# A change to a kernel

A Trainium2 kernel in raw Bass. Each change is traced through the code before it is run; then its result is given, and at the end why.

## The inputs

From the reference program:

~~~python
D_MODEL = 2048
BATCH = 1
SEQ = 256
DEPTH = 1
DEC_BATCH = 8
DEC_SEQ = 1
PAST_LEN = 256
PAGE_SIZE = 128
N_META = 16
SB_HEADS = 16
SB_HEAD_DIM = 64
D_ATTN = SB_HEADS * SB_HEAD_DIM
SB_SCALE = SB_HEAD_DIM ** -0.5
SB_BIAS_INIT = -7.0
Q_BLOCK = 128
D_CONV = D_MODEL // 2
CONV_WIDTH = 31
PEER_HEADS = 8
PEER_N_KEYS = 128
PEER_N_EXPERTS = PEER_N_KEYS * PEER_N_KEYS
PEER_QUERY_DIM = 256
PEER_HALF = PEER_QUERY_DIM // 2
PEER_TOPK = 16
PEER_TOKEN_CHUNK = 128
IN_COLS = 3 * D_ATTN + 2 * D_CONV + 2 * D_MODEL
SPLITS = (D_ATTN, 2 * D_ATTN, 3 * D_ATTN, 3 * D_ATTN + 2 * D_CONV, 3 * D_ATTN + 2 * D_CONV + D_MODEL)
RMS_EPS = 1e-6
LN_EPS = 1e-5
kernel_name = "hybrid_stickbreak_conformer_peer_step"
_drawn_inputs = setup_inputs
def setup_inputs(seed: int = 0) -> dict:
    key = jax.random.key(seed)
    ks = jax.random.split(key, 24)
    n_pages = PAST_LEN // PAGE_SIZE
    n_used = DEC_BATCH * n_pages
    n_pool = n_used + (n_used + 3) // 4
    f32 = jnp.float32
    def nrm(k, shape, scale):
        return jax.random.normal(k, shape, f32) * scale
    page_table = jax.random.permutation(ks[0], n_pool)[:n_used].reshape(DEC_BATCH, n_pages).astype(jnp.int32)
    return {
        'x_prompt': nrm(ks[1], (BATCH, SEQ, D_MODEL), 1.0),
        'x_sample': nrm(ks[2], (DEC_BATCH, DEC_SEQ, D_MODEL), 1.0),
        'cache_k': nrm(ks[3], (DEPTH, n_pool, PAGE_SIZE, SB_HEADS, SB_HEAD_DIM), 1.0),
        'cache_v': nrm(ks[4], (DEPTH, n_pool, PAGE_SIZE, SB_HEADS, SB_HEAD_DIM), 1.0),
        'state_conv': nrm(ks[5], (DEPTH, DEC_BATCH, CONV_WIDTH - 1, D_CONV), 0.5),
        'page_table': page_table,
        'meta_tokens': nrm(ks[6], (N_META, D_MODEL), 1.0),
        'norm_mix_g': 1.0 + nrm(ks[7], (DEPTH, D_MODEL), 0.02),
        'w_in': nrm(ks[8], (DEPTH, D_MODEL, IN_COLS), D_MODEL ** -0.5),
        'sb_bias': SB_BIAS_INIT + nrm(ks[22], (DEPTH, SB_HEADS), 0.1),
        'w_dw': nrm(ks[9], (DEPTH, CONV_WIDTH, D_CONV), CONV_WIDTH ** -0.5),
        'b_dw': nrm(ks[10], (DEPTH, D_CONV), 0.02),
        'conv_ln_g': 1.0 + nrm(ks[11], (DEPTH, D_CONV), 0.02),
        'conv_ln_b': nrm(ks[12], (DEPTH, D_CONV), 0.02),
        'w_branch_attn': nrm(ks[13], (DEPTH, D_ATTN, D_MODEL), D_ATTN ** -0.5),
        'w_branch_conv': nrm(ks[14], (DEPTH, D_CONV, D_MODEL), D_CONV ** -0.5),
        'w_out': nrm(ks[15], (DEPTH, D_MODEL, D_MODEL), D_MODEL ** -0.5),
        'norm_ffn_g': 1.0 + nrm(ks[16], (DEPTH, D_MODEL), 0.02),
        'w_query': nrm(ks[17], (DEPTH, D_MODEL, PEER_HEADS * PEER_QUERY_DIM), D_MODEL ** -0.5),
        'sub_keys': nrm(ks[18], (DEPTH, 2, PEER_N_KEYS, PEER_HALF), PEER_HALF ** -0.5),
        'expert_u': nrm(ks[19], (DEPTH, PEER_N_EXPERTS, D_MODEL), D_MODEL ** -0.5),
        'expert_v': nrm(ks[20], (DEPTH, PEER_N_EXPERTS, D_MODEL), 0.5 * PEER_HEADS ** -0.5),
        'norm_final_g': 1.0 + nrm(ks[21], (D_MODEL,), 0.02),
    }
def setup_inputs(seed=0):
    import zlib
    import numpy as np
    out = dict(_drawn_inputs(seed))
    spreads = {}
    factors = {'cache_k': 3.058,
     'cache_v': 2.873,
     'sb_bias': 8.0,
     'b_dw': 3.749,
     'conv_ln_g': 4.952,
     'conv_ln_b': 5.439,
     'w_branch_attn': 2.854,
     'norm_ffn_g': 4.301,
     'norm_final_g': 2.759}
    for name, (base, spread) in spreads.items():
        noise = np.random.default_rng([zlib.crc32(name.encode()), seed]).standard_normal(out[name].shape)
        drawn = base * np.exp(spread * noise) if base else spread * noise
        out[name] = __import__('jax').numpy.asarray(drawn.astype(out[name].dtype))
    for name, factor in factors.items():
        out[name] = (out[name] * factor).astype(out[name].dtype)
    return out
~~~

## The kernel

This version passes the check below. Parts that the changes do not touch are left out, as marked.

~~~python
from contextlib import ExitStack
import concourse.bass as bass
from concourse import mybir
F32 = mybir.dt.float32
F32R = mybir.dt.float32r
U32 = mybir.dt.uint32
I32 = mybir.dt.int32
ACT = mybir.ActivationFunctionType
ALU = mybir.AluOpType
AX_X = mybir.AxisListType.X
P = 128
D = 2048
KD = D // P
SEQ, DEC, META = 256, 8, 16
LIVE = SEQ + DEC
NT = LIVE + META
HEADS, HD = 16, 64
DA = HEADS * HD
KA = DA // P
# ... lines 20 to 22 left out
PAGES = 2
# ... lines 24 to 54 left out
def program(nc, ctx, weights, xT, gains, u_tiles, expert_v, v_rows, cache_k, cache_v, stateT, page_table, sb_bias,
          w_dwT, conv_vecs, sub_keysT, yT, kvT, conv_p, conv_s):
    at = {}
    base = 16512
    def place(name, offset, shape, dt=F32):
        size = 4
        for n in shape[1:]:
            size *= n
        t = nc.alloc_sbuf_tensor_at(name, shape, dt, offset=base + offset)
        at[name] = -(-(offset + size) // 32) * 32
        return t
# ... lines 66 to 68 left out
    ident = place("ident", at["lo3"], [P, P])
    ones = place("ones", at["ident"], [P, P])
    iota = place("iota", at["ones"], [P, P])
    gain = place("gain", at["iota"], [P, 3, KD])
    bias = place("bias", at["gain"], [P, HEADS])
    eps = place("eps", at["bias"], [P, 2])
    pages = place("pages", at["eps"], [P, DEC * PAGES], I32)
    page_f = place("page_f", at["pages"], [P, DEC * PAGES])
    part = place("part", at["page_f"], [P, 2])
    rows = place("rows", at["part"], [P, DEC * PAGES], I32)
    neg_tri = place("neg_tri", at["rows"], [P, P])
# ... lines 80 to 85 left out
    total = place("total", at["rows"], [P, LIVE])
    widx = place("widx", at["rows"], [P, RT, PH, PK], I32)
    ust = [place(f"ust{b}", at["total"] + 4 * TG * b, [P, TG]) for b in range(2)]
    wsum = place("wsum", at["ust1"], [P, RT, 1, PK])
    sums = place("sums", at["wsum"], [P, 2, TT, PH])
# ... lines 91 to 93 left out
    same = place("same", at["gu"], [P, TG])
    poff = place("poff", at["same"], [P, 3])
    assert at["poff"] <= early
    X = 38400
    assert early <= X
# ... lines 99 to 103 left out
    attn = place("attn", at["yc"], [P, KA, LIVE])
    qkv = place("qkv", at["attn"], [P, 3 * KA, NT])
    work = place("work", at["qkv"], [P, 4, NT])
# ... lines 107 to 112 left out
    cv = place("cv", at["h_lo"], [P, KC, PADC + META + SEQ])
# ... lines 114 to 118 left out
    qb = [place("qb0", X, [P, DA]), place("qb1", X + 11 * 1056, [P, DA])]
    prod = place("prod", at["qb0"], [P, DA])
    q8 = place("q8", at["qb0"], [DEC, DA])
    zd = place("zd", X + 8 * 1056, [P, DEC, PAGES, HEADS])
    ed = place("ed", at["zd"], [P, DEC, PAGES, HEADS])
    sd = place("sd", at["ed"], [P, DEC, PAGES, HEADS])
    assert at["sd"] <= X + 11 * 1056 and at["qb1"] <= X + 16 * 1056
    ring = place("ring", X + 16 * 1056, [P, 4, DA])
    assert at["ring"] <= Y
    GH = 4
    ZW, ZM = GH * 384, 256
    z = place("z", Y, [P, ZW + ZM])
    e = place("e", at["z"], [P, ZW + ZM])
    vn = place("vn", at["e"], [P, 2, 2, P])
    vb = place("vb", at["vn"], [GH * META, 2, P])
    assert at["vb"] <= at["x"]
    sp_hi = place("sp_hi", at["stn"], [P, ZW + ZM], F32R)
    kvbd = place("kvbd", at["sp_hi"], [P, 2 * KA, GH * META])
    selb = place("selb", at["kvbd"], [P, 7 * META])
    tri16 = place("tri16", at["selb"], [GH * META, GH * META])
# ... lines 139 to 147 stand in the diff
    tri16_r = place("tri16_r", at["selb_r"], [GH * META, GH * META], F32R)
    zeros = place("zeros", at["tri16_r"], [P, TD])
    assert at["zeros"] <= 212800
# ... lines 151 to 158 stand in the diff
    mx = [place("mx_hi", QK + 33792, [P, KD, LIVE], F32R), place("mx_lo", QK + 50688, [P, KD, LIVE], F32R)]
    t2 = place("t2", at["mx_lo"], [P, 2, LIVE])
    W2 = Y + 110592
    work2 = place("work2", W2, [P, 4, LIVE])
# ... lines 163 to 172 left out
    assert at["gat2"] <= at["scratch"]
# ... lines 174 to 194 left out
    assert Y + 4 * offs[0] <= W2
    gsel = carve(4 * PH * PK).rearrange("p (q t k) -> p q t k", q=2, t=2)
    SPARE_PAIR = spare // TD // 2
    assert offs[0] <= NK * LIVE
# ... lines 199 to 202 left out
    assert at["gidx"] <= 212800
    x2 = place("x2", X, [P, KD, LIVE])
    whl = [place(f"whl{s}", (at["scratch"], at["W"])[s], [P, 2, 2, TD], F32R) for s in range(2)]
    assert at["whl0"] <= at["chosen"] and 3 * (at["whl1"] - at["W"]) <= at["wld"] - at["W"]
# ... lines 207 to 209 left out
    assert at["half_sum"] <= at["fin_r"]
    gat = [place(f"gat{b}", at["fin_r"] + 4096 * b, [P, HALF * P]) for b in range(2)]
    assert at["gat1"] <= Y
    gat.append(gat2)
    ps = ctx.enter_context(nc.psum_tensor("ps", [P, 8, 512], F32))
# ... lines 215 to 219 left out
    q_dram = nc.dram_tensor("q_spill", [DEC, DA], F32, kind="Internal").ap()
# ... lines 221 to 265 left out
    def pe_tile(pe, i, b, rhs, n, bank=None):
# ... lines 267 to 312 left out
    def norm_scaled(src, slots, s, j, g, rs, n):
        nc.vector.scalar_tensor_tensor(out=slots[:, s, 0:n], in0=src[:, j, 0:n],
                                       scalar=gain[:, g, j:j + 1] if isinstance(j, int) else gain[:, g, bass.ds(j, 1)],
# ... lines 316 to 336 left out
    page_in = [sem(f"page_in{s}") for s in range(4)]
    page_used, zd_done, q_tr, q8_done = sem("page_used"), sem("zd_done"), sem("q_tr"), sem("q8_done")
    q_out_dram, pick_done, epad_zero = sem("q_out_dram"), sem("pick_done"), sem("epad_zero")
    qb_in = [sem("qb_in0"), sem("qb_in1")]
    vm_ready, dec_out = sem("vm_ready"), sem("dec_out")
# ... lines 342 to 348 left out
    t_added, a_ready, o_ready, o_done = sem("t_added"), sem("a_ready"), sem("o_ready"), sem("o_done")
    act_go, pe_go, dve_go = sem("act_go"), sem("pe_go"), sem("dve_go")
    NG = HEADS // GH
    NP = DEC * PAGES
# ... lines 353 to 359 left out
    PAIR_SOFT = PAIR_K + DEC
    PAIR_PAGES = PAIR_SOFT + 2
# ... lines 362 to 369 left out
        both = [fresh.pop(0)]
# ... lines 371 to 385 left out
    assert sum(TAPS_IN) >= TAPS_LEFT and len(STATE_AT) == KC
    ZCOLS = [slice(0, (ZW + ZM) // 2), slice((ZW + ZM) // 2, ZW + ZM)]
# ... lines 388 to 400 left out
    with nc.Block() as block:
        @block.sync
        def _(sp):
# ... lines 404 to 423 left out
            sp.dma_start(kvT.rearrange("(j p) t -> p j t", p=P), qkv[:, KA:3 * KA, :]).then_inc(kv_done, 16)
            stream(PAIR_V + 2, PAIR_GLU + 2)
            sp.wait_ge(conv_done, 3 * KC)
            sp.dma_start(conv_p.rearrange("(j p) t -> p j t", p=P), cv[:, :, META + SEQ:]).then_inc(kv_done, 16)
# ... lines 428 to 433 left out
        def _(pool):
# ... lines 435 to 440 left out
            nc.gpsimd.memset(ident[:], 0.0).then_inc(const_ready, 1)
# ... lines 442 to 448 left out
            nc.gpsimd.affine_select(out=ident[:], in_=ident[:], compare_op=ALU.not_equal, fill=1.0, base=0,
# ... lines 450 to 457 left out
                           allow_small_or_imprecise_dtypes=True).then_inc(const_ready, 1)
            nc.gpsimd.iota(part[:], pattern=[[0, 2]], base=0, channel_multiplier=1,
                           allow_small_or_imprecise_dtypes=True).then_inc(part_ready, 1)
            pool.wait_ge(rows_ready, 1)
# ... lines 462 to 471 stand in the diff
                page(n)
            pool.wait_ge(const_ready, 10 + KC)
            nc.gpsimd.memset(kvbd[:], 0.0).then_inc(bd_made, 1)
            nc.gpsimd.memset(selb[:], 0.0).then_inc(bd_made, 1)
            nc.gpsimd.memset(m16[:], 1.0).then_inc(bd_made, 1)
            nc.gpsimd.memset(z[:, ZW:ZW + ZM], 0.0).then_inc(bd_ready, 1)
            nc.gpsimd.memset(epad[:], 0.0).then_inc(epad_zero, 1)
            nc.gpsimd.affine_select(out=tri16[:].rearrange("p (a b) -> p a b", a=GH),
                                    in_=neg_tri[0:GH * META, 0:GH * META].rearrange("p (a b) -> p a b", a=GH),
                                    compare_op=ALU.is_ge, fill=0.0, base=META - 1, pattern=[[META, GH], [0, META]],
                                    channel_multiplier=-1).then_inc(bd_ready, 1)
            pool.wait_ge(bd_made, 3)
            nc.gpsimd.memset(selb[:, 3 * META:4 * META], -1.0).then_inc(bd_ready, 1)
            nc.gpsimd.affine_select(out=m16[:], in_=m16[:], compare_op=ALU.is_ge, fill=0.0, base=0,
                                    pattern=[[-META, GH]], channel_multiplier=1).then_inc(bd_made, 1)
            pool.wait_ge(bd_made, 4)
            nc.gpsimd.affine_select(out=m16[:], in_=m16[:], compare_op=ALU.is_ge, fill=0.0, base=META - 1,
                                    pattern=[[META, GH]], channel_multiplier=-1).then_inc(bd_ready, 1)
# ... lines 490 to 494 left out
            for n in range(4, NP + 4):
                pool.wait_ge(page_used, n - 3)
                page(n)
                if n % 2 and n < NP:
# ... lines 499 to 501 left out
            for n in range(4):
                pool.wait_ge(page_in[n], 16 * 5)
            for r in range(2):
                for odd in range(2):
                    c = 2 * META * odd + META * r
                    pool.wait_ge(bd_ready, 4 + 2 * r + odd)
                    nc.gpsimd.tensor_copy(
                        kvbd[HD * r:HD * r + HD].rearrange("p (j o) c -> p j o c", o=2)[:, :, odd, c:c + META],
                        qkv[HD * r:HD * r + HD, KA:3 * KA].rearrange("p (j o) t -> p j o t", o=2)[:, :, odd, LIVE:NT])\
                        .then_inc(bd_ready, 1)
            pool.wait_ge(bd_ready, 8)
            for n in range(NP + 4, 2 * NP):
                pool.wait_ge(page_used, n // 4 * 4)
# ... lines 515 to 519 left out
        def _(act):
# ... lines 521 to 533 left out
            def copy_out(b):
                def f(i):
                    nc.scalar.copy(qkv[:, 2 * i + b, :], ps[:, b, 0:NT]).then_inc(tile_free[b], 1)
# ... lines 537 to 557 left out
            def keep_z(g):
                act.wait_ge(z_ready, 2 * (g + 1))
                for i in (0, 2, 1, 3):
                    nc.scalar.activation(main_of(z, i), main_bank(i), ACT.Identity,
                                         bias=bias[:, GH * g + i:GH * g + i + 1]).then_inc(z_kept, 1)
                act.wait_ge(last_ready, 2 * (g + 1))
                for i in (0, 2, 1, 3):
                    nc.scalar.activation(last_of(z, i), last_bank(i), ACT.Identity,
                                         bias=bias[:, GH * g + i:GH * g + i + 1]).then_inc(z_kept, 1)
# ... lines 567 to 592 left out
            for i in range(PAIR_V, PAIR_GLU):
                for r in range(4):
                    split_hi(act, 8 * i, AHEAD + r)
                    if i == PAIR_SOFT and r == 3:
                        act.wait_ge(d_vec, 1)
                        nc.scalar.activation(ed[:], zd[:], ACT.Abs).then_inc(d_act, 1)
                tile_done(act, i, 0)
                glu_gate(i)
                for r in range(4):
# ... lines 602 to 606 left out
                        act.wait_ge(d_act, 2)
                        nc.scalar.activation(ed[:], ed[:], ACT.Ln, bias=1.0).then_inc(d_act, 1)
                    if i == PAIR_PAGES and r == 0:
                        act.wait_ge(epad_zero, 1)
# ... lines 611 to 619 stand in the diff
                hi_one(t, 0)
                keep_z(g)
                hi_one(t, 1)
                abs_z(g)
# ... lines 624 to 639 left out
                nc.scalar.copy(sp_hi[:], e[:]).then_inc(sp_parts, 1)
# ... lines 641 to 654 left out
                if g == NG - 1:
# ... lines 656 to 658 left out
                    act.wait_ge(o_done, 3)
                    act.wait_ge(d_vec, 3)
                    nc.scalar.copy(at_p[0][:, 0:KA // 2], attn[:, 0:KA // 2]).then_inc(at_hi, 1)
# ... lines 662 to 664 left out
                if g == NG - 1:
                    act.wait_ge(o_done, NG + 1)
                    nc.scalar.copy(at_p[0][:, KA // 2:KA], attn[:, KA // 2:KA]).then_inc(at_hi, 1)
                out(t + 7)
        @block.tensor
        def _(pe):
            pe.sem_inc(o_done, 1)
# ... lines 672 to 691 left out
            for j in range(KA):
                m = pe.transpose(ps[0:DEC, 2 + j // 4, P * (j % 4):P * (j % 4) + P], qkv[:, j, SEQ:LIVE], ident[:])
# ... lines 694 to 699 left out
            def head(g, i):
                r, j = HD * (i % 2), 2 * g + i // 2
                return qkv[r:r + HD, j], qkv[r:r + HD, KA + j]
            def values(g):
                pe.wait_ge(o_done, g + 1)
                for blk in range(2):
                    for j in range(2):
                        m = pe.transpose(ps[:, 5, P * (2 * blk + j):P * (2 * blk + j) + P], qkv[:, 2 * KA + 2 * g + j, P * blk:P * blk + P],
                                         ident[:])
                m.then_inc(vt_ready, 1)
                for j in range(2):
                    pe.transpose(ps[0:GH * META, 7, ZM + P * j:ZM + P * j + P], kvbd[:, KA + 2 * g + j, :],
                                 ident[:])
            def scores(g):
                for i in range(GH):
                    q, k = head(g, i)
                    m = pe.matmul(main_bank(i), k[:, 0:P], q[:, 0:SEQ], start=True, stop=True)
# ... lines 717 to 720 left out
                for i in range(GH):
                    q, k = head(g, i)
                    m = pe.matmul(last_bank(i), k[:, P:SEQ], q[:, P:SEQ], start=True, stop=True)
# ... lines 724 to 731 stand in the diff
                pe.wait_ge(sp_parts, 3 * (g + 1))
                for b in range(2):
                    o = ps[:, 2 + b, :]
# ... lines 735 to 741 left out
                for n in range(2):
                    m = pe.matmul(ps[:, 4, :], neg_tri_r[:], parts[n][:, 1024:ZW], start=n == 0, stop=n == 1)
                m.then_inc(t_ready, 1)
                o = ps[0:GH * META, 7, 0:ZM]
                for n in range(2):
                    pe.matmul(o, tri16_r[:], parts[n][0:GH * META, ZW:], start=n == 0, stop=False)
                for i in range(GH):
                    mine = selb_r[:, META * (3 - i):META * (7 - i)]
                    for n in range(2):
                        pe.matmul(o, mine, main_of(parts[n], i), start=False, stop=False)
                    for n in range(2):
                        m = pe.matmul(o[:, P:256], mine, last_of(parts[n], i), start=False,
                                      stop=i == GH - 1 and n == 1)
                m.then_inc(tm_ready, 1)
            def outputs(g):
# ... lines 757 to 764 stand in the diff
                        pe.matmul(o, vn[:, 0, j, HD * r:HD * r + HD], main_of(e, i), start=False,
                                  stop=False, skip_group_check=True)
                        m = pe.matmul(o[:, P:256], vn[:, 1, j, HD * r:HD * r + HD], last_of(e, i),
                                      start=False, stop=True, skip_group_check=True)
                m.then_inc(o_ready, 1)
            def suffix_decode():
                pe.wait_ge(d_vec, 2)
                pe.matmul(ps[:, 6, 0:256], neg_tri[:], sd[:], start=True, stop=False)
                pe.matmul(ps[:, 6, 0:256].rearrange("p (b g h) -> p b g h", b=DEC, g=PAGES)[:, :, 0, :], neg_ones[:],
                          sd[:, :, 1, :], start=False, stop=True).then_inc(d_pe, 1)
            def page_outputs(q):
                for s in range(4):
# ... lines 777 to 791 stand in the diff
                    pe.wait_ge(tile_free[b], i + 1)
                    pe_tile(pe, i, b, h, NT)
                if i == PAIR_PAGES - 1:
                    suffix_decode()
                if i == PAIR_PAGES:
# ... lines 797 to 805 stand in the diff
            for t in range(GATE_TILES):
                gate_tile(t)
                if t in T_AFTER:
                    suffix_sums(T_AFTER.index(t))
# ... lines 810 to 817 left out
        def _(dve):
# ... lines 819 to 830 left out
            def q_out(t):
                tile_done(dve, t // 2, t % 2)
                bank = t if t < 4 else t % 2
                nc.vector.scalar_tensor_tensor(out=qkv[:, t, 0:LIVE], in0=ps[:, bank, 0:LIVE], scalar=HD ** -0.5,
# ... lines 835 to 876 left out
            nc.vector.tensor_scalar(rows[:], page_f[:], float(P), part[:, 0:1], ALU.mult,
                                    ALU.add).then_inc(rows_ready, 1)
            four(split_lo, dve, PAIR_Q, 0)
            dve.wait_ge(q_tr, 1)
# ... lines 881 to 894 stand in the diff
                if 2 * b + g:
                    dve.wait_ge(zd_done, 2 * b + g)
                nc.vector.tensor_tensor(prod[:], ring[:, 2 * (b % 2) + g, :], qb[b % 2][:], ALU.mult)\
                    .then_inc(page_used, 1)
            def page_sums(b, g):
# ... lines 900 to 909 stand in the diff
                tile_done(dve, i, 1)
                dve.wait_ge(tile_free[0], i + 2)
                nc.vector.tensor_tensor(cv[:, c, PADC + META:], ps[:, 1, 0:SEQ], sg[:, 0:SEQ], ALU.mult)\
                    .then_inc(conv_done, 1)
                nc.vector.tensor_tensor(cv[:, c, PADC:PADC + META], ps[:, 1, LIVE:NT], sg[:, LIVE:NT], ALU.mult)\
                    .then_inc(conv_done, 1)
                nc.vector.tensor_tensor(stn[:, c, :], ps[:, 1, SEQ:LIVE], sg[:, SEQ:LIVE], ALU.mult)\
# ... lines 917 to 920 left out
            def first_tap(c):
                nc.vector.tensor_scalar(yc[:, c, 0:SEQ], cv[:, c, META:META + SEQ], dw[:, c, 0:1],
                                        cvec[:, 0, c:c + 1], ALU.mult, ALU.add).then_inc(tap_done, 1)
            def tap(j, k):
                return nc.vector.scalar_tensor_tensor(out=yc[:, j, 0:SEQ], in0=cv[:, j, k + META:k + META + SEQ],
                                                      scalar=dw[:, j, k:k + 1], in1=yc[:, j, 0:SEQ],
# ... lines 927 to 936 left out
            for i in range(PAIR_K, PAIR_GLU):
                b = i - PAIR_K
                for k in range(8):
# ... lines 940 to 943 left out
                    if 0 <= last < NP and k % 4 == 1:
                        page_sums(last // PAGES, last % PAGES)
                    if i == PAIR_SOFT and k == 2:
                        dve.wait_ge(zd_done, NP)
                        vchain(nc.vector.tensor_tensor(zd[:], zd[:], spread(spread(bias[:], 1, PAGES), 1, DEC),
                                                       ALU.add))
                        vwait(dve)
                        nc.vector.tensor_scalar(sd[:], zd[:], 0.0, None, ALU.max).then_inc(d_vec, 1)
# ... lines 952 to 955 left out
                    if i == PAIR_SOFT + 1 and k == 4:
# ... lines 957 to 961 left out
                        vchain(nc.vector.tensor_tensor(bm4[:], bias[0:GH * META].rearrange("p (g i) -> p g i", i=GH),
                                                       spread(m16[:], 1, NG), ALU.mult))
                        vwait(dve)
                        vchain(nc.vector.tensor_reduce(bm[:], bm4[:], AX_X, ALU.add))
                    if i == PAIR_PAGES and k == 1:
# ... lines 967 to 976 stand in the diff
                if i >= PAIR_V:
                    glu_out(i - PAIR_V)
            def lo_one(t, r):
                split_lo(dve, 8 * (PAIR_GLU + t // 2), 4 * (t % 2) + AHEAD + r)
# ... lines 981 to 986 left out
            def state_conv(js):
                for j in js:
# ... lines 989 to 991 left out
                    vchain(nc.vector.tensor_reduce(yc[:, j, SEQ:LIVE], stp[:], AX_X, ALU.add))
                    vwait(dve)
            def state_newest():
                dve.sem_inc(st_free, 1)
                for j in range(KC):
                    vchain(nc.vector.scalar_tensor_tensor(out=yc[:, j, SEQ:LIVE], in0=stn[:, j, :],
                                                          scalar=dw[:, j, PADC:TAPS], in1=yc[:, j, SEQ:LIVE],
                                                          op0=ALU.mult, op1=ALU.add))
                vwait(dve)
                vchain(nc.vector.tensor_tensor(yc[:, :, SEQ:LIVE], yc[:, :, SEQ:LIVE], spread(cvec[:, 0, :], 2, DEC),
                                               ALU.add))
            def keep_values(g):
                dve.wait_ge(zm_ready, g + 1)
                nc.vector.tensor_scalar(z[0:GH * META, ZW:], ps[0:GH * META, 7, 0:ZM], bm[:, g:g + 1], None,
                                        ALU.add).then_inc(z_masked, 1)
                nc.vector.tensor_copy(vb[:].rearrange("p j n -> p (j n)"), ps[0:GH * META, 7, ZM:2 * ZM])\
                    .then_inc(vn_ready, 1)
            def mask_z(g):
                for n, c in ((GH, z[:, 0:1024].rearrange("p (i c) -> p i c", i=GH)[:, :, 0:P]),
                             (2 * GH, z[:, 1024:ZW].rearrange("p (i c) -> p i c", i=GH))):
                    dve.wait_ge(z_kept, 2 * GH * g + n)
                    nc.vector.tensor_tensor(c, c, spread(pen[:], 1, GH), ALU.add).then_inc(z_masked, 1)
# ... lines 1014 to 1018 left out
            def softplus_lo(g, part_of):
                dve.wait_ge(sp_parts, 3 * g + 1)
                cols = ZCOLS[part_of]
                nc.vector.tensor_tensor(sp_lo[:, cols], e[:, cols], sp_hi[:, cols].bitcast(F32),
                                        ALU.subtract).then_inc(sp_parts, 1)
            def add_sums(g):
                zh = z[:, 0:ZW].rearrange("p (i c) -> p i c", i=3)
                dve.wait_ge(t_ready, g + 1)
                nc.vector.tensor_tensor(zh, ps[:, 2:5, :], zh, ALU.add).then_inc(t_added, 1)
                dve.wait_ge(tm_ready, g + 1)
                nc.vector.tensor_tensor(z[0:GH * META, ZW:], ps[0:GH * META, 7, 0:ZM], z[0:GH * META, ZW:],
                                        ALU.add).then_inc(t_added, 1)
            def keep_outputs(g):
                dve.wait_ge(o_ready, g + 1)
# ... lines 1033 to 1039 stand in the diff
                taps = list(taps_of(t))
                if t - 1 in T_AFTER:
                    g = T_AFTER.index(t - 1)
                    lo_one(t, 0)
# ... lines 1044 to 1050 left out
                elif t - 1 in Z_AFTER or t - 1 in O_AFTER:
# ... lines 1052 to 1069 left out
                    if t == GATE_TILES - 1:
                        dve.wait_ge(at_hi, 2)
                        nc.vector.tensor_tensor(at_p[1][:, KA // 2:KA], attn[:, KA // 2:KA],
# ... lines 1073 to 1095 left out
                if t == GATE_TILES - 3:
                    dve.wait_ge(at_hi, 1)
                    nc.vector.tensor_tensor(at_p[1][:, 0:KA // 2], attn[:, 0:KA // 2],
# ... lines 1099 to 1144 left out
    def mid_scalar(act):
        def sigmoid(q):
            t = slice(SIG * q, SIG * (q + 1))
            nc.scalar.activation(gates[:, t, :], gates[:, t, :], ACT.Sigmoid).then_inc(sig_done, 1)
        sigmoid(0)
        for m in range(32):
# ... lines 1151 to 1168 left out
            if m in (23, 25):
                js = slice(KC // 2 * ((m - 23) // 2), KC // 2 * ((m - 23) // 2 + 1))
                act.wait_ge(silu_done, KC)
                nc.scalar.copy(cv_p[0][:, js], yc[:, js]).then_inc(cv_hi, 1)
        with act.Fori(PAIR_CV, PAIR_BR) as i:
            for b in range(2):
# ... lines 1175 to 1177 left out
                nc.scalar.copy(mx[0][:, bass.ds(2 * n, 2), :], gates[:, bass.ds(2 * n, 2), :]).then_inc(mx_hi, 1)
        with act.Fori(PAIR_BR, PAIR_OUT) as i:
            for b in range(2):
# ... lines 1181 to 1184 left out
                nc.scalar.activation(raw2[0][:, t, :], x[:, t, 0:LIVE], ACT.Copy, scale=gain[:, 1, bass.ds(t, 1)])\
# ... lines 1186 to 1242 left out
        def query_tile(i, b, at=3):
# ... lines 1244 to 1264 left out
    def mid_vector(dve):
        for m in range(32):
# ... lines 1267 to 1280 left out
            if m in (24, 26):
                js = slice(KC // 2 * ((m - 24) // 2), KC // 2 * ((m - 24) // 2 + 1))
# ... lines 1283 to 1294 left out
        with dve.Fori(PAIR_CV, PAIR_BR) as i:
            for b in range(2):
# ... lines 1297 to 1299 left out
                nc.vector.tensor_tensor(t2[:], gates[:, bass.ds(2 * n + KD, 2), :], ps[:, 2 * b:2 * b + 2, 0:LIVE],
                                        ALU.mult).then_inc(t1_done, 1)
                dve.wait_ge(t1_done, n + 1)
                nc.vector.tensor_tensor(gates[:, bass.ds(2 * n, 2), :], gates[:, bass.ds(2 * n, 2), :], t2[:],
# ... lines 1304 to 1306 left out
                nc.vector.tensor_tensor(mx[1][:, bass.ds(2 * n, 2), :], gates[:, bass.ds(2 * n, 2), :],
                                        mx[0][:, bass.ds(2 * n, 2), :].bitcast(F32), ALU.subtract)\
                    .then_inc(mx_lo, 2)
        dve.wait_ge(x_back, 16)
        with dve.Fori(PAIR_BR, PAIR_OUT) as i:
            for b in range(2):
# ... lines 1313 to 1321 left out
                nc.vector.scalar_tensor_tensor(out=raw2[1][:, t, :], in0=x[:, t, 0:LIVE],
                                               scalar=gain[:, 1, bass.ds(t, 1)],
# ... lines 1324 to 1326 left out
        def query_out(i, b):
            tile_done(dve, i, b)
            head = i - PAIR_OUT if isinstance(i, int) else bass.ds(i - PAIR_OUT, 1)
            nc.vector.tensor_tensor(qdec[:, b, head, :], ps[:, b, SEQ:LIVE],
                                    rstd2[:, SEQ:LIVE] if isinstance(i, int) else rstd2[:, SEQ:LIVE].unsqueeze(1),
                                    ALU.mult).then_inc(dec_query, 1)
            nc.vector.tensor_tensor(qry[:, b, 0:SEQ], ps[:, b, 0:SEQ], rstd2[:, 0:SEQ], ALU.mult)\
# ... lines 1334 to 1396 left out
    assert CHUNKS - UP_CHUNKS == FIRST and 4 * (LATE - FIRST + 4) == TG and 3 * (NK // 8) == TG and GROUPS == (16, 32)
# ... lines 1398 to 1406 left out
    assert HEAD_SPLITS % 4 == 0 and PAIR_S[-1] == PAIR_R and PAIR_R + 5 - PAIR_QRY <= SPARE_PAIR
    def bank(j):
        return (j + 2) % 8
    def gather_rows(n):
# ... lines 1411 to 1413 left out
        nc.gpsimd.indirect_dma_start(gat[row_slot(n)][:], None, v_rows,
                                     bass.IndirectOffsetOnAxis(ap=index, axis=0)).then_inc(gat_in[row_slot(n)], 16)
    def halves(eng, w_part, split, between, after_pass):
        def half(p, i, k, last=2):
# ... lines 1418 to 1423 left out
        for p in range(2):
            if p == 0:
                with eng.Fori(0, FIRST) as i:
                    for k in range(8):
                        half(0, i, k)
                for first, last in ((FIRST, SECOND), (SECOND, LATE)):
                    between(0, None, None)
                    with eng.Fori(first, last) as i:
                        for k in range(8):
                            half(0, i, k)
            else:
                for k in range(8):
                    half(1, 0, k)
                with eng.Fori(1, LATE) as i:
                    for k in range(8):
                        half(1, i, k)
            for i in range(LATE, NK // 8):
                for k in range(8):
                    if p == 0 or i < NK // 8 - 1 or k < 6:
                        half(p, i, k)
                    elif k == 6:
                        half(p, i, k, 1)
            after_pass(p)
    def chunk(i, k):
        n = 8 * i + k
        return bass.ds(n % NK if isinstance(i, int) else n, 2)
    def experts_sync(sp):
# ... lines 1451 to 1453 left out
        def cells_in(m, h):
            sp.dma_start(wld[:, h], w_dram[bass.ds(4 * m, 4)].rearrange("n p t -> p n t")).then_inc(w_in[h], 16)
# ... lines 1456 to 1471 left out
        for hd in range(PH):
            at_h, at_k = slice(DEC * hd, DEC * hd + DEC), slice(PK * hd, PK * hd + PK)
# ... lines 1474 to 1477 left out
        for g, n in enumerate(GROUPS):
            rows_of = slice(G_FIRST[g], G_FIRST[g] + n)
# ... lines 1480 to 1523 left out
        for first, last in ((1, CHUNKS - UP_CHUNKS - 1), (CHUNKS - UP_CHUNKS - 1, NK // 8 - 1)):
            with sp.Fori(first, last) as i:
# ... lines 1526 to 1531 left out
                sp.dma_start(x2[:, bass.ds(i, 1)], x2_dram[:, bass.ds(i, 1)]).then_inc(x2_in, 16)
# ... lines 1533 to 1540 left out
    def experts_gpsimd(pool):
# ... lines 1542 to 1547 left out
        def add_cells(hd, t, k):
            n = P if t == 0 else TD - P
            nc.gpsimd.indirect_dma_start(w_cells, bass.IndirectOffsetOnAxis(ap=widx[0:n, t, hd, k:k + 1], axis=0),
# ... lines 1551 to 1564 left out
        def gather_u(j):
            nc.gpsimd.indirect_dma_start(gu[:, j:j + 1], None, u_rows,
                                         bass.IndirectOffsetOnAxis(ap=gidx[:, 0, j:j + 1], axis=0))\
# ... lines 1568 to 1587 left out
    def experts_scalar(act):
        def gelu(i, b):
            n = 2 * (i - PAIR_QRY) + b
            nc.scalar.activation(W[:, bass.ds(n, 1), :], ps[:, b:b + 1, 0:TD], ACT.Gelu_apprx_tanh)
# ... lines 1592 to 1649 left out
    def experts_vector(dve):
# ... lines 1651 to 1661 left out
        def top16(rows, tiles, scores, out, q0, base):
# ... lines 1663 to 1674 left out
            for t in range(tiles):
                for q in range(2):
                    part_, v, ix = scores[rows, t, q, :], top1[rows, t, q, :], idx1[rows, t, q, :]
# ... lines 1678 to 1682 left out
            ts = slice(0, tiles)
            c, m = cand[rows, ts], eq[rows, ts]
            step(nc.vector.tensor_tensor(c, spread(top1[rows, ts, 0, :], 3, PK), spread(top1[rows, ts, 1, :], 2, PK),
                                         ALU.add))
            step(nc.vector.tensor_copy(idx1f[rows, ts], idx1[rows, ts].bitcast(U32)))
            for t in range(tiles):
                part_, v, ix = cand[rows, t].rearrange("p a b -> p (a b)"), top2[rows, t], pos2[rows, t]
# ... lines 1690 to 1701 left out
            step(nc.vector.tensor_scalar(pab[rows, 0, ts].bitcast(U32), pos2[rows, ts].bitcast(U32), 4, None,
                                         ALU.logical_shift_right))
            step(nc.vector.tensor_scalar(pab[rows, 1, ts].bitcast(U32), pos2[rows, ts].bitcast(U32), 15, None,
                                         ALU.bitwise_and))
            after()
            for q in range(2):
                step(nc.vector.tensor_copy(pabf[rows, q, ts], pab[rows, q, ts].bitcast(U32)))
            step(nc.vector.tensor_copy(out(2), top2[rows, ts].rearrange("p t (o k) -> p t o k", o=1)))
            for q in range(2):
                lo_next(q0)
                after()
                ranks = spread(spread(iota[rows, 0:PK], 1, PK), 1, tiles)
                step(nc.vector.tensor_tensor(m, spread(pabf[rows, q, ts], 3, PK), ranks, ALU.is_equal))
# ... lines 1715 to 1729 left out
        def soft_second(b):
            w, total_w, back = weights_of(b)
            dve.wait_ge(soft_act, b + 1)
            nc.vector.tensor_reduce(total_w, w, AX_X, ALU.add).then_inc(soft, 1)
# ... lines 1734 to 1782 left out
        def sel_from_choices():
# ... lines 1784 to 1788 left out
            nc.vector.tensor_reduce(poff[:, 1:2], mod8, AX_X, ALU.add).then_inc(sel_seen, 1)
# ... lines 1790 to 1929 left out
    def experts_tensor(pe):
# ... lines 1931 to 1933 left out
        def f(c, k, r, start, stop, again=False):
# ... lines 1935 to 1946 left out
            for j in range(QT):
                m = pe.matmul(ps[:, bank(QT * r + j), 0:TD], b[:, j], whl[k // 2 % 2][:, k % 2, 0], start=False, stop=stop,
                              skip_group_check=True)
# ... lines 1950 to 1998 left out
def build(nc, arrays):
    args = {}
    for name, v in arrays.items():
        args[name] = nc.dram_tensor(name, v.shape, mybir.dt.from_np(v.dtype), kind="ExternalInput").ap()
    rows = args["expert_v"].rearrange("r (h d) -> (r h) d", h=2)
    args["expert_v"] = args["expert_v"].rearrange("(a n) (h d) -> h n a d", a=NK, h=2)
    outs = {"yT": (P, KD, LIVE), "kvT": (2 * DA, NT), "conv_p": (DC, TAPS - 1), "conv_s": (P, KC, DEC, TAPS - 1)}
    for name, shape in outs.items():
        args[name] = nc.dram_tensor(name, shape, F32, kind="ExternalOutput").ap()
# ... lines 2008 to 2058 left out
~~~

## The check

Each version is built for the chip and then run in the instruction-level simulator with its race detector on. The run must end, and the outputs must be finite and agree with the reference within bounds. A version can fail by a data race, a semaphore race, a deadlock, NaN or inf, wrong values, a read of memory that it has not written, or a refusal by the build. The simulator fills memory that was never written with NaN and refuses most reads of bytes that still belong to an earlier tile.

## Change 1, to the kernel above

~~~diff
--- before.py
+++ after.py
@@ -139,9 +139,8 @@
     m16 = place("m16", at["tri16"], [GH * META, GH])
     bm4 = place("bm4", at["m16"], [GH * META, HEADS // GH, GH])
     bm = place("bm", at["bm4"], [GH * META, HEADS // GH])
-    heads8 = place("heads8", at["bm"], [P, 2, 2, 2])
-    sel = place("sel", at["heads8"], [P, 2, 2])
-    mk16 = place("mk16", at["sel"], [P, HEADS])
+    heads8 = place("heads8", at["bm"], [P, DEC])
+    mk16 = place("mk16", at["heads8"], [P, HEADS])
     neg_tri_r = place("neg_tri_r", at["mk16"], [P, P], F32R)
     neg_ones_r = place("neg_ones_r", at["neg_tri_r"], [P, P], F32R)
     selb_r = place("selb_r", at["neg_ones_r"], [P, 7 * META], F32R)
@@ -151,8 +150,8 @@
     sp_lo = place("sp_lo", at["qkv"], [P, ZW + ZM], F32R)
     assert at["sp_lo"] <= Z
     epad = place("epad", at["stn"], [P, DEC * PAGES, 32])
-    vm = [place("vm0", at["epad"], [P, DA]), place("vm1", at["z"], [P, DA])]
-    assert at["vm0"] <= at["sp_hi"] and at["vm1"] <= at["e"]
+    vm = place("vm", at["epad"], [P, DA])
+    assert at["vm"] <= at["sp_hi"]
     QK = at["attn"]
     at_p = [place("at_hi", QK, [P, KA, LIVE], F32R), place("at_lo", QK + 8448, [P, KA, LIVE], F32R)]
     cv_p = [place("cv_hi", QK + 16896, [P, KC, LIVE], F32R), place("cv_lo", QK + 25344, [P, KC, LIVE], F32R)]
@@ -462,10 +461,10 @@
             pool.wait_ge(tile_free[0], PAIR_Q + 1)
             pool.wait_ge(tile_free[1], PAIR_Q + 1)
             def page(n):
-                cache = cache_k if n < NP else cache_v
+                cache, at_n = (cache_k, n) if n < NP else (cache_v, 4 * (n % 4) + (n - NP) // 4)
                 nc.gpsimd.indirect_dma_start(
                     ring[:, n % 4, :], None, cache,
-                    bass.IndirectOffsetOnAxis(ap=rows[:, n % NP:n % NP + 1], axis=0)).then_inc(page_in[n % 4], 16)
+                    bass.IndirectOffsetOnAxis(ap=rows[:, at_n:at_n + 1], axis=0)).then_inc(page_in[n % 4], 16)
             def query(b):
                 nc.gpsimd.dma_start(qb[b % 2][:], q_dram[b:b + 1, :].broadcast_to([P, DA])).then_inc(qb_in[b % 2], 16)
             for n in range(4):
@@ -611,9 +610,9 @@
                         act.wait_ge(d_vec2, 1)
                         for c in range(2):
                             nc.scalar.activation(
-                                epad[:].rearrange("p (S c s) m -> p S c s m", S=2, c=2)
-                                [:, :, c, :, HEADS * c:HEADS * c + HEADS],
-                                zd[:].rearrange("p (S c w) g h -> p S c (w g) h", S=2, c=2)[:, :, c],
+                                epad[:].rearrange("p (c g s) m -> p c g s m", c=2, g=PAGES)
+                                [:, c, :, :, HEADS * c:HEADS * c + HEADS],
+                                zd[:].rearrange("p (s c) g h -> p c g s h", c=2)[:, c],
                                 ACT.Exp).then_inc(d_act, 1)
             for g in range(NG):
                 t = Z_AFTER[g] + 1
@@ -724,8 +723,9 @@
                     if i >= 2:
                         m.then_inc(last_ready, 1)
                 for j in range(2):
-                    m = pe.matmul(ps[0:GH * META, 7, 0:ZM], kvbd[:, 2 * g + j, :], qkv[:, 2 * g + j, 0:SEQ],
-                                  start=j == 0, stop=j == 1)
+                    mine = slice(2 * META * j, 2 * META * j + 2 * META)
+                    m = pe.matmul(ps[mine, 7, 0:ZM], kvbd[:, 2 * g + j, mine], qkv[:, 2 * g + j, 0:SEQ],
+                                  start=True, stop=True)
                 m.then_inc(zm_ready, 1)
             def suffix_sums(g):
                 parts = sp_hi, sp_lo
@@ -757,8 +757,10 @@
                 pe.wait_ge(vn_ready, 2 * (g + 1))
                 pe.wait_ge(a_ready, g + 1)
                 for j in range(2):
-                    pe.matmul(ps[:, 6, 256 * j:256 * j + 256], vb[:, j, :], e[0:GH * META, ZW:], start=True,
+                    mine = slice(2 * META * j, 2 * META * j + 2 * META)
+                    pe.matmul(ps[:, 6, 256 * j:256 * j + 256], vb[mine, j, :], e[mine, ZW:], start=j == 0,
                               stop=False, skip_group_check=True)
+                for j in range(2):
                     for r in range(2):
                         i = 2 * j + r
                         o = ps[HD * r:HD * r + HD, 6, 256 * j:256 * j + 256]
@@ -777,15 +779,15 @@
                     pe.wait_ge(page_in[s], 16 * (4 + q + 1))
                 for half in range(2):
                     for s in range(4):
-                        m = pe.matmul(ps[32 * s:32 * s + 32, 2 + 2 * (q // 2) + half, :], epad[:, 4 * q + s, :],
-                                      ring[:, s, 512 * half:512 * half + 512], start=q % 2 == 0, stop=q % 2 == 1)
+                        m = pe.matmul(ps[32 * s:32 * s + 32, 2 + half, :], epad[:, 4 * q + s, :],
+                                      ring[:, s, 512 * half:512 * half + 512], start=q == 0, stop=q == 3)
                         if half:
                             m.then_inc(page_used, 1)
-            def pick_heads(S):
-                pe.wait_ge(vm_ready, S + 1)
+            def pick_heads():
+                pe.wait_ge(vm_ready, 1)
                 for j in range(KA):
-                    m = pe.matmul(ps[:, 6, 8 * j + 4 * S:8 * j + 4 * S + 4], vm[S][:, P * j:P * j + P],
-                                  sel[:].rearrange("p c w -> p (c w)"), start=True, stop=True)
+                    m = pe.matmul(ps[:, 6, DEC * j:DEC * j + DEC], vm[:, P * j:P * j + P], heads8[:], start=True,
+                                  stop=True)
                 m.then_inc(dec_out, 1)
             for i in range(PAIR_V, PAIR_GLU):
                 for b in range(2):
@@ -797,9 +799,8 @@
                     pe.wait_ge(d_act, 5)
                 if PAIR_PAGES <= i < PAIR_PAGES + 4:
                     page_outputs(i - PAIR_PAGES)
-            pe.wait_ge(pick_done, 4)
-            for S in range(2):
-                pick_heads(S)
+            pe.wait_ge(pick_done, 2)
+            pick_heads()
             pe.wait_ge(bd_ready, 8)
             values(0)
             scores(0)
@@ -881,14 +882,11 @@
             nc.vector.tensor_copy(q8[:], ps[0:DEC, 2:4, :].rearrange("p a b -> p (a b)")).then_inc(q8_done, 1)
             four(split_lo, dve, PAIR_Q, 1)
             dve.wait_ge(const_ready, 10 + KC)
-            nc.vector.tensor_reduce(heads8[:].rearrange("p w g c -> p (w g c)"),
-                                    ident[:].rearrange("p (b h) -> p b h", h=HEADS), AX_X, ALU.add)\
+            nc.vector.tensor_reduce(heads8[:], ident[:].rearrange("p (b h) -> p b h", h=HEADS), AX_X, ALU.add)\
                 .then_inc(pick_done, 1)
             nc.vector.tensor_reduce(mk16[:], ident[:].rearrange("p (b h) -> p h b", h=HEADS), AX_X, ALU.add)\
                 .then_inc(pick_done, 1)
             dve.wait_ge(pick_done, 2)
-            nc.vector.tensor_tensor(sel[:], heads8[:, :, 0, :].rearrange("p w c -> p c w"),
-                                    heads8[:, :, 1, :].rearrange("p w c -> p c w"), ALU.add).then_inc(pick_done, 2)
             def page_products(b, g):
                 dve.wait_ge(page_in[2 * (b % 2) + g], 16 * (b // 2) + 16)
                 dve.wait_ge(qb_in[b % 2], 16 * (b // 2) + 16)
@@ -900,10 +898,10 @@
                 dve.wait_ge(page_used, 2 * b + g + 1)
                 nc.vector.tensor_reduce(zd[:, b, g, :], prod[:].rearrange("p (h d) -> p h d", h=HEADS), AX_X,
                                         ALU.add).then_inc(zd_done, 1)
-            def page_heads(S):
-                dve.wait_ge(page_used, NP + 8 * S + 8)
-                nc.vector.tensor_tensor(vm[S][:].rearrange("p (h d) -> p h d", h=HEADS),
-                                        ps[:, 2 + 2 * S:4 + 2 * S, :].rearrange("p a (h d) -> p (a h) d", d=HD),
+            def page_heads():
+                dve.wait_ge(page_used, 2 * NP)
+                nc.vector.tensor_tensor(vm[:].rearrange("p (h d) -> p h d", h=HEADS),
+                                        ps[:, 2:4, :].rearrange("p a (h d) -> p (a h) d", d=HD),
                                         spread(mk16[:], 2, HD), ALU.mult).then_inc(vm_ready, 1)
             def glu_out(c):
                 i = PAIR_V + c
@@ -967,10 +965,8 @@
                         dve.wait_ge(d_pe, 1)
                         nc.vector.tensor_tensor(zd[:].rearrange("p b g h -> p (b g h)"), ps[:, 6, 0:256],
                                                 zd[:].rearrange("p b g h -> p (b g h)"), ALU.add).then_inc(d_vec2, 1)
-                    if i == PAIR_PAGES + 3 and k == 1:
-                        page_heads(0)
                     if i == PAIR_PAGES + 4 and k == 3:
-                        page_heads(1)
+                        page_heads()
                     if i > PAIR_V:
                         for j, tp in tap_order[i - 1 - PAIR_V][2 * k:2 * k + 2]:
                             early_tap(j, tp)
@@ -1033,7 +1029,7 @@
                 nc.vector.tensor_copy(attn[:, 2 * g:2 * g + 2, 0:SEQ],
                                       ps[:, 6, :].rearrange("p (j t) -> p j t", j=2)).then_inc(o_done, 1)
             first_tap(KC - 1)
-            dve.wait_ge(dec_out, 2)
+            dve.wait_ge(dec_out, 1)
             nc.vector.tensor_copy(attn[:, :, SEQ:LIVE], ps[:, 6, 0:KA * DEC].rearrange("p (j b) -> p j b", j=KA))\
                 .then_inc(d_vec, 1)
             for t in range(GATE_TILES):
~~~

### Trace

1. Hunks in order.
- H1: `heads8` becomes [P, DEC], `sel` goes; later tiles move down 32 bytes.
- H2: one `vm` after `epad`; `vm1` over `e` goes.
- H3: V page n reads column `4*(n%4) + (n-NP)//4` of `rows`.
- H4: new views of `epad` and `zd` for the Exp.
- H5: meta scores, two matmuls into partitions `mine` of bank 7, each `start=True`.
- H6: meta value matmuls sliced to `mine`, `start=j == 0`, in their own loop, bank 6.
- H7: `page_outputs` accumulates q = 0..3 in banks 2, 3; `pick_heads` runs once, with `heads8`.
- H8: PE waits `pick_done` 2.
- H9: `heads8` written flat; the `sel` add (+2) goes.
- H10: `page_heads` waits `page_used` 2*NP, reads banks 2:4.
- H11: `page_heads(0)` goes.
- H12: `dec_out` wait 2 becomes 1.

2. H1, H2. `heads8` is 8 floats in both forms, 32 bytes. `sel` was 16 bytes padded to 32, so the total shrinks. `vm` has the place and the assert of `vm0`. Its only writer is `page_heads`, ahead of `vm_ready`.

3. H3. `rows` column is 2b+g. With n = 16+4q+s: n%4 = s, (n-16)//4 = q, column 4s+q. Trips: n=16 gives 0, n=17 gives 4, n=22 (q=1, s=2) gives 9, n=31 gives 15. The map is a permutation of 0..15. Column 4s+q = 2b+g gives g = q%2, b = 2s + q//2. Slots and `page_in` counts are unchanged.

4. H4. The `epad` index is 8c+4g+s under "(c g s)", and `zd` has b = 2s+c under "(s c)". Both views after `[:, c]` are [P, 2, 4, 16]. `page_outputs` reads `epad[:, 4*q+s]`, so q = 2c+g, c = q//2, g = q%2, b = 2s+c. That agrees with step 3. Check q=1, s=2: index 6, c=0, g=1, b=4, column 9 = 2*4+1. The weights land in columns 16c..16c+15; the other half stays zero from the memset behind `epad_zero`. Each operand has three free dims, with partitions from dim 0.

5. H7, accumulation. Output row 32s+16c+h collects sequence 2s+c, so row = 16b+h. Each (bank 2+half, quadrant s) gets `start` at q=0, a full 512-column write, then three adds. The groups differ in quadrant or bank. For q=2,3 the zero half of `epad` adds 0 to rows of c=0. Does another `start` hit banks 2, 3 between q=0 and q=3? The printed loop has `pe_tile(pe, i, b, h, NT)` with no `bank` argument, evacuated from `ps[:, b]` and `ps[:, 1]`, and `suffix_decode` in bank 6. The body of `pe_tile` is left out.

6. H9, H7 pick. `heads8[p, b]` is 1 where p//16 = b; `mk16[p, h]` is 1 where p%16 = h. `vm[16b+h]` keeps the columns of head h. `vm[:, 128j:..].T @ heads8` gives [128, 8] at bank 6 columns 8j..8j+7, matching the reader's "p (j b)". The eight `start=True` matmuls clear bits only and nothing accumulates.

7. H8, H10, H12, counts. `pick_done` now reaches exactly 2, and PE waits 2. `page_used` takes 16 from the products and 4 per q: 32 = 2*NP, the value the old `page_heads(1)` used (16+8+8). `vm_ready` and `dec_out` each reach 1 here, and both waits are 1. The removed wait `page_used` 24 ordered only the removed read. Is `q8`'s read of banks 2:4 still ahead of q=0? Those matmuls wrote banks 2, 3 at q=0 before too; they sit behind `d_act` 5, which follows `d_vec2`, later on DVE. `scores(0)` follows `pick_heads`, which waits `vm_ready`, so the DVE read of banks 2:4 is complete before reuse.

8. H5. The `kvbd` copy puts tile parity `odd`, half r at columns 32*odd+16r. Tile 2g+j has odd = j, so its nonzero columns are exactly 32j..32j+31 = `mine`. Output partitions 0..31 and 32..63 are quadrants 0 and 1. K = 128 for both, so these are column tiles. Each `start` clears its own quadrant, and values equal the old sum. `values` put its `kvbd` transposes in columns 256..511 of bank 7; their data survive a bit clear and `keep_values` only reads them.

9. H6, values. `vb[:, j, :]` is the transpose of `kvbd[:, KA+2g+j, :]`, nonzero on rows 32j..32j+31 only, so slicing drops zeros. j=0 with `start` clears bank 6 on all four quadrants and writes columns 0..255. j=1 finds columns 256..511 clear and overwrites. The later matmuls add on set bits. This is the disjoint-column idiom of the Trainium skill page "PSUM — Partial Sum Buffer". Arithmetically the hunk holds.

10. H6, neighbours on TensorE. j=0 has `vb[0:32, 0, :]` and `e[0:32, ZW:]`: K = 32 starting at partition 0, row tile 0. j=1 has `vb[32:64, 1, :]` and `e[32:64, ZW:]`: K = 32 starting at partition 32, row tile 32. Both outputs are `ps[:, 6, ...]`, 128 partitions of bank 6, 256 columns each, so all four quadrants are shared. The new `for j in range(2):` line splits the loop, which makes the two matmuls consecutive. Neither carries `then_inc` and no `pe.wait_ge` stands between them; the printed waits (`vn_ready`, `a_ready`) precede both. Before the change both had K = 64 from partition 0, one row tile.

11. Does queue order separate them? The Trainium skill page "TensorE: Matmul & The Clock Gate" says matmuls start and end in program order, and also that K=32 matmuls on distinct row groups run concurrently, starting a few nanoseconds apart. The PSUM page states that different row tiles may not access one bank at once, that software must synchronise them, and that two such writes into one bank and quadrant raised the collision error at 4 or more fp32 columns; disjoint columns do not avoid a collision. Here 256 columns stream from each tile into bank 6. `skip_group_check=True` names a group check, and is no wait. The suspicion does not close: the pair is an unordered bank conflict, first met in `outputs(0)` and repeated for g = 1..3.

12. Same test on H7. The `page_outputs` matmuls have K = 128 and differ in column tile and quadrant, and `pick_heads` has K = 128 throughout, so neither pairs two row tiles.

13. Weighing. Indices, counts, space and accumulation flags close in steps 2 to 9, and no deadlock appears. The one open fault is the pair of row-tiled writes into bank 6, present on every schedule because the instructions are adjacent with no semaphore. Forecast: the run fails as a data race, a PSUM bank conflict in `outputs(0)`.

Verdict before the run: it fails with a data race (chance of passing: 22 in 100).

### Result

The version failed with a data race.

~~~text
PsumBankConflict: PSUM bank conflict (core 0): PE WRITE(ps) and the earlier PE WRITE(ps) both use PSUM bank 6, partitions 0-31, and nothing orders them: the earlier instruction is PE instruction #2360 and engine PE is only synchronized with PE instructions through #2311. PSUM collision: two Tensor Engine matmuls from different row tiles (stationary operands at SBUF partitions 0 and 32, tiling mode 32x128) write the same PSUM bank quadrant (partitions 0-127 and 0-127) without ordering. The PE array runs different row tiles of one tiling mode concurrently; on trn2 this is NRT error 1004 (PSUM_COLLISION) at 4 or more fp32 columns per matmul and silently wrong sums at 1-2 columns.
Prior Instruction I-3902 :  PE Matmult wait:S[a_ready]>=1 out=[dt.float32@ps_set+3072:[[4096, 128], [1, 256]]] in=[dt.float32@e_113_set+1536:[[1792, 32], [1, 256]], dt.float32@vb_115_set:[[256, 32], [1, 128]]] start_tensor_calc=True stop_tensor_calc=False tile_size=(32, 128) tile_position=(0, 0) 
Current Instruction I-3903 :  PE Matmult out=[dt.float32@ps_set+3328:[[4096, 128], [1, 256]]] in=[dt.float32@e_113_set+58880:[[1792, 32], [1, 256]], dt.float32@vb_115_set+8320:[[256, 32], [1, 128]]] start_tensor_calc=False stop_tensor_calc=False tile_size=(32, 128) tile_position=(32, 0) 
~~~

## Trying a fix

Steps 10 and 11 found it: I-3902 at tile position (0, 0) and I-3903 at (32, 0) are the `vb[mine, j, :]` pair into bank 6. Both need one row tile; unsliced K = 64 supplies that without a semaphore, keeping the single `start`.

~~~diff
--- before.py
+++ after.py
@@ -758,6 +758,5 @@
                 pe.wait_ge(a_ready, g + 1)
                 for j in range(2):
-                    mine = slice(2 * META * j, 2 * META * j + 2 * META)
-                    pe.matmul(ps[:, 6, 256 * j:256 * j + 256], vb[mine, j, :], e[mine, ZW:], start=j == 0,
+                    pe.matmul(ps[:, 6, 256 * j:256 * j + 256], vb[:, j, :], e[0:GH * META, ZW:], start=j == 0,
                               stop=False, skip_group_check=True)
                 for j in range(2):
~~~

Both matmuls now start at partition 0 with K = 64, the row tile of the version that passed, so queue order suffices. The extra rows of `vb` are exact zeros and `e` is written there. No count or space changes. The remaining risk is the single `start`: j=1 relies on j=0 clearing the whole bank, as step 9 argues. A later fault hidden by this stop is possible but nothing printed points to one. Chance of passing: 88 in 100.

The patched version passed the check.

The run confirms that the row-tile conflict is gone and no other fault stops the check; it was not run on a chip. The patch cures the fault and gives up H6's K = 32 slicing, while its split loop and single `start` stay. "Both need one row tile" is too strong: a completion wait between the two matmuls, or separate banks, would also do.

## Why change 1 failed

The rule comes from the Trainium skill page "PSUM — Partial Sum Buffer": different row tiles may not write one bank quadrant at once, and software must order them. In the earlier kernel both matmuls took 64 partitions from partition 0, one row tile, so queue order sufficed. A run on a chip would be exposed to the same collision: at 256 columns, above the threshold of 4, the page reports error 1004 (this kernel not run on a chip).

The trace in hindsight. Steps 10 and 11 decided it, and both hold. The patched version keeps every other hunk, which bears out in the simulator the counts of step 7. It says little of the index maps of steps 3, 4, 6 and 8: `sb_bias` is about -7·8 = -56 in these inputs, so the attention weights are close to zero and a wrong map would hardly move the outputs. Those maps rest on the reading of the code. Claims that rested on left-out lines include the banks of `pe_tile` in step 5, and the count behind `d_act` 5 in step 7. Step 9's shared-bank `start=j == 0` scheme did run in the patched version, with unsliced operands, but the same small weights make its values a weak test; the sliced value matmuls are not in that version.

To carry over. When a change slices matmul operands along partitions so that they start at different multiples of 32, check the output banks: unordered matmuls from different row tiles of one tiling mode must not share a bank quadrant, even on disjoint columns.
